# A change to a kernel

A Trainium2 kernel in raw Bass. Each change is traced through the code before it is run; then its result is given, and at the end why.

## The inputs

From the reference program:

~~~python
D_MODEL = 2048
BATCH = 1
SEQ = 256
DEPTH = 1
DEC_BATCH = 8
DEC_SEQ = 8
PAST_LEN = 2048
PAGE_SIZE = 128
E_A = D_MODEL // 2
HA = 4
DA = E_A // HA
CHUNK = 128
HB = 4
E_B = D_MODEL // 2
DV = E_B // HB
DK = DV // 2
K_B = HB * DK
GATE_RANK = 16
GATE_TAU = 16.0
GLA_CHUNK = 16
PLE_DIM = 256
EPS = 1e-6
SPLIT_SIZES = (E_A, E_A, E_A, K_B, K_B, E_B, E_B, GATE_RANK, D_MODEL, D_MODEL)
N_IN = sum(SPLIT_SIZES)
kernel_name = "hybrid_gmlp_gla_gated_merge_step"
_drawn_inputs = setup_inputs
def setup_inputs(seed: int = 0) -> dict:
    key = jax.random.key(seed)
    ks = jax.random.split(key, 20)
    f32 = jnp.float32
    nrm = lambda k, shape, scale: jax.random.normal(k, shape, f32) * scale
    return {
        "x_prompt": nrm(ks[0], (BATCH, SEQ, D_MODEL), 1.0),
        "x_sample": nrm(ks[1], (DEC_BATCH, DEC_SEQ, D_MODEL), 1.0),
        "p_prompt": nrm(ks[2], (DEPTH, BATCH, SEQ, PLE_DIM), 1.0),
        "p_sample": nrm(ks[3], (DEPTH, DEC_BATCH, DEC_SEQ, PLE_DIM), 1.0),
        "state_gla": nrm(ks[4], (DEPTH, DEC_BATCH, HB, DK, DV), 0.5),
        "g_pre": 1.0 + nrm(ks[5], (DEPTH, D_MODEL), 0.05),
        "w_in": nrm(ks[6], (DEPTH, D_MODEL, N_IN), D_MODEL ** -0.5),
        "g_v": 1.0 + nrm(ks[7], (DEPTH, E_A), 0.05),
        "w_s": nrm(ks[8], (DEPTH, HA, CHUNK, CHUNK), CHUNK ** -0.5),
        "b_s": 1.0 + nrm(ks[9], (DEPTH, HA, CHUNK), 0.1),
        "w_a2": nrm(ks[10], (DEPTH, GATE_RANK, K_B), GATE_RANK ** -0.5),
        "b_a": nrm(ks[11], (DEPTH, K_B), 0.1),
        "g_o": 1.0 + nrm(ks[12], (DEPTH, HB, DV), 0.05),
        "w_pa": nrm(ks[13], (DEPTH, E_A, D_MODEL), E_A ** -0.5),
        "w_pb": nrm(ks[14], (DEPTH, E_B, D_MODEL), E_B ** -0.5),
        "w_o": nrm(ks[15], (DEPTH, D_MODEL, D_MODEL), D_MODEL ** -0.5),
        "g_post": 1.0 + nrm(ks[16], (DEPTH, D_MODEL), 0.05),
        "w_pg": nrm(ks[17], (DEPTH, D_MODEL, D_MODEL), D_MODEL ** -0.5),
        "w_pe": nrm(ks[18], (DEPTH, PLE_DIM, D_MODEL), PLE_DIM ** -0.5),
    }
def setup_inputs(seed=0):
    import zlib
    import numpy as np
    out = dict(_drawn_inputs(seed))
    spreads = {}
    factors = {}
    for name, (base, spread) in spreads.items():
        noise = np.random.default_rng([zlib.crc32(name.encode()), seed]).standard_normal(out[name].shape)
        drawn = base * np.exp(spread * noise) if base else spread * noise
        out[name] = __import__('jax').numpy.asarray(drawn.astype(out[name].dtype))
    for name, factor in factors.items():
        out[name] = (out[name] * factor).astype(out[name].dtype)
    return out
~~~

## The kernel

This version passes the check below. Parts that the changes do not touch are left out, as marked.

~~~python
from contextlib import ExitStack, contextmanager
import concourse.bass as bass
import numpy as np
from concourse import mybir
F32, F32R, I32 = mybir.dt.float32, mybir.dt.float32r, mybir.dt.int32
ACT = mybir.ActivationFunctionType
ALU = mybir.AluOpType
P = 128
D = 2048
SEQ, CHUNK = 256, 128
DEC_B, DEC_L = 8, 8
DEC = DEC_B * DEC_L
T = SEQ + DEC
EA = EB = D // 2
HA, HB = 4, 4
WAVE = 4
DV, DK = EB // HB, EB // HB // 2
RANK, TAU, EPS = 16, 16.0, 1e-6
PLE = 256
KX = D // P
KE = EA // P
UK = 8
BLK = 32
NBLK = SEQ // BLK
MID = BLK // 2 - 1
GRP = BLK // DEC_L
S_K = 0
S_Q = S_K + HB
S_V = S_Q + HB
S_ZB = S_V + KE
S_VA = S_ZB + KE
S_ZA = S_VA + KE
S_U = S_ZA + KE
S_GATE = S_U + KE
S_WO = S_GATE + 3 * KX
S_PE = S_WO + KX
S_PG = S_PE + 2
STEPS = S_PG + KX
UNITS = 2 * STEPS
C_GPRE, C_GV, C_GO, C_BA, C_GPOST, C_PARAMS = 0, KX, KX + KE, KX + 2 * KE, KX + 2 * KE + HB, 2 * KX + 2 * KE + HB
C_ID, C_ONE, C_ATT, C_ATS, C_RESET = 0, P, 2 * P, 3 * P, 3 * P + DEC
C_CONSTS = C_RESET + T
class Tally:
    def __init__(self, sem, value=0):
        self.sem, self.base, self.k = sem, value, 0
    @property
    def value(self):
        return self.base + self.k
    def up(self, ins):
        ins.then_inc(self.sem, 1)
        self.k += 1
    def next(self, eng, n=1):
        self.k += n
        eng.wait_ge(self.sem, self.value)
@contextmanager
def repeat(eng, n, per):
    starts = {t: t.value for t in per}
    with eng.Fori(0, n) as i:
        for t, by in per.items():
            t.base, t.k = starts[t] + by * i, 0
        yield i
        for t, by in per.items():
            assert t.k == by, (t.sem, t.k, by)
    for t, by in per.items():
        t.base, t.k = starts[t] + by * n, 0
def build(nc, A, O):
    ctx = ExitStack()
    with ctx:
        XC = 8
        XB = KX // XC
        def sem(name):
            return ctx.enter_context(nc.semaphore(name))
        KB = 1024
        start = -(-nc.sbuf_base // 64) * 64
        SMALL = 19 * KB + 256
        total = 188 * KB + SMALL
        ctx.enter_context(nc.sbuf_tensor("arena", [P, (total + start - nc.sbuf_base + 3) // 4 + 1], F32))
        def at(name, off, shape, dtype=F32):
            assert off + int(np.prod(shape[1:])) * 4 <= total, name
            return nc.alloc_sbuf_tensor_at(name, shape, dtype, offset=start + off)
        W0, XG0, M0, Y0, X0, C0 = 0, 48 * KB, 88 * KB, 128 * KB, 168 * KB, 188 * KB
        TB = T * 4
        raw = at("w_raw", W0, [P, 4, UK, P])
        whi = at("w_hi", W0 + 16 * KB, [P, 4, UK, P], F32R)
        wlo = at("w_lo", W0 + 32 * KB, [P, 4, UK, P], F32R)
        xhi = at("x_hi", XG0, [P, KX, T], F32R)
        xlo = at("x_lo", XG0 + 20 * KB, [P, KX, T], F32R)
# ... lines 88 to 92 left out
        squares = at("squares", M0 + 2 * slot, [P, KX, T])
# ... lines 94 to 123 left out
        att_s = at("att_dec", Y0 + 16 * KB, [DEC, HB, DEC])
# ... lines 125 to 127 left out
        att0 = at("att0", Y0 + 33 * KB, [P, HB, SEQ])
        att1 = at("att1", Y0 + 37 * KB, [P, HB, P])
        wr_raw = at("w_alr_raw", Y0 + 25 * KB, [P, KX, BLK])
        wr = at("w_alr_scaled", Y0 + 27 * KB, [P, KX, BLK])
# ... lines 132 to 136 left out
        ylo = [at(n, Y0 + o * KB, [P, KE, T], F32R) for n, o in (("ya_lo", 10), ("yb_lo", 30))]
        h_sb = at("h", Y0, [P, KX, T])
        x_sb = at("x_sb", X0, [P, KX, T])
        v_sb = at("v_b", X0, [P, KE, T])
        va_sb = at("v_a", X0, [P, KE, T])
        sp_sb = at("spatial", X0, [P, KE, T])
        zb_gate = at("zb_gate", X0 + 10 * KB, [P, KE, T])
        mo_sb = at("mo", X0, [P, KX, T])
        off = C0
        small = {}
        for name, shape in (("params", [P, C_PARAMS]), ("consts", [P, C_CONSTS]), ("w_s_t", [P, HA, CHUNK]),
                            ("w_s_dec", [DEC, HA, DEC]), ("b_s_sb", [P, HA, CHUNK]), ("decays", [P, HB, 2 * NBLK + 8]),
                            ("r_tok", [P, T]), ("tmp", [P, 4, T]), ("sig", [P, 2, T]), ("warm", [P, 8])):
            small[name] = at(name, off, shape)
            off += -(-int(np.prod(shape[1:])) * 4 // 32) * 32
        par, con, wst, wsb, bs = (small[n] for n in ("params", "consts", "w_s_t", "w_s_dec", "b_s_sb"))
        decays, r_tok, tmp, sig = (small[n] for n in ("decays", "r_tok", "tmp", "sig"))
        ident, ones = con[:, C_ID:C_ID + P], con[:, C_ONE:C_ONE + P]
        def col(c, i):
            return par[:, c + i:c + i + 1]
        def new_tokens(x):
            return x[:, :, SEQ:T].rearrange("p h (b t) -> p b h t", t=DEC_L)
        bank = [ctx.enter_context(nc.psum_tensor(f"bank{b}", [P, 512], F32)) for b in range(8)]
        VT_STEPS = (4, 4, 8, 8, 8, 8)
        OP_BANKS = ((6, 7), (2, 3))
        PE_BANKS = ((4, 5, 6, 7), (0, 1, 2, 3), (4, 5, 6, 7), (0, 1, 2, 3))
        VAT_BANKS = ((2, 3), (6, 7), (2, 3))
        O_NORM = tuple(S_ZA + 5 + 2 * h for h in range(HB))
        D64, D128, DDEC = NBLK, NBLK + 4, NBLK + 5
        PG_BANKS = (4, 5, 6, 7)
        Q_BANKS = (6, 7, 0, 1)
        NORM_BANK = 3
        x_loaded = [sem(f"x_loaded{c}") for c in range(XC)]
        x_first, w_first = sem("x_first_loaded"), sem("w_first_loaded")
        hi_first, lo_first = sem("w_first_hi"), sem("w_first_lo")
        par_loaded, consts_loaded, alrw_loaded = sem("par_loaded"), sem("consts_loaded"), sem("alrw_loaded")
        raw_loaded = [sem(f"raw_loaded{q}") for q in range(4)]
        hi_ready = sem("hi_ready")
        lo_ready = sem("lo_ready")
# ... lines 176 to 178 left out
        x_rounded, x_split = sem("x_rounded"), sem("x_split")
        alr_done, alr_ready = sem("alr_done"), sem("alr_ready")
        tables_loaded = sem("tables_loaded")
        squared = sem("squared")
        sq_ready = sem("sq_ready")
# ... lines 184 to 191 left out
        att_zeroed, att_done, att_masked = sem("att_zeroed"), sem("att_done"), sem("att_masked")
# ... lines 193 to 222 left out
        @block.sync
        def _(sp):
            def load_x(c):
                sp.dma_start(x_sb[:, XB * c:XB * c + XB, :], A["x_t"][:, XB * c:XB * c + XB, :])\
                  .then_inc(x_loaded[c], 16)
            def load_unit(u):
                sp.dma_start(raw[:, u % 4], A["w_units"][u]).then_inc(raw_loaded[u % 4], 16)
            sp.dma_start(x_sb[:, 0:1, :], A["x_t"][:, 0:1, :]).then_inc(x_first, 16)
            sp.dma_start(par[:, :], A["params"]).then_inc(par_loaded, 16)
            sp.dma_start(x_sb[:, 1:2, :], A["x_t"][:, 1:2, :]).then_inc(x_loaded[0], 16)
            for c in range(1, 4):
                load_x(c)
                load_unit(c)
            for c in range(4, XC):
                load_x(c)
            for u in range(4, 8):
                sp.wait_ge(lo_ready, u - 3)
                load_unit(u)
                if u == 5:
                    for dst, name in ((con, "consts"), (wa2, "w_a2_rows"), (wst, "w_s_t"), (wsb, "w_s_dec"),
                                      (bs, "b_s_rows")):
                        sp.dma_start(dst[:], A[name]).then_inc(consts_loaded, 16)
            with sp.Fori(2, UNITS // 4) as i:
                for q in range(4):
                    sp.wait_ge(lo_ready, 4 * i + (q - 3))
                    sp.dma_start(raw[:, q], A["w_units"][4 * i + q]).then_inc(raw_loaded[q], 16)
        @block.scalar
        def _(act):
            sig_t, m_full_t, out_t = Tally(sig_done), Tally(m_full), Tally(out_ready)
            def copy_o_prompt(n):
                act.wait_ge(op_done, n + 1)
                for c in range(2):
                    i = 4 * n + 2 * c
                    act.activation(o_sb[:, i:i + 2, 0:SEQ],
                                   bank[OP_BANKS[n][c]][:, :].rearrange("p (i t) -> p i t", i=2), ACT.Copy)\
                       .then_inc(op_copied, 1)
            def split_hi(s, i=None):
                for half in range(2):
                    q = 2 * (s % 2) + half
                    turn = 16 * ((s + 2) // 2 + 1)
                    used = 2 * (s + 2) + half - 3
                    act.wait_ge(raw_loaded[q], turn if i is None else 16 * i + turn)
                    act.wait_ge(units_used, used if i is None else 4 * i + used)
                    act.activation(whi[:, q], raw[:, q], ACT.Copy).then_inc(hi_ready, 1)
            act.dma_start(raw[:, 0, 0:WAVE], A["w_units"][0][:, 0:WAVE]).then_inc(w_first, 16)
            act.dma_start(raw[:, 0, WAVE:UK], A["w_units"][0][:, WAVE:UK]).then_inc(raw_loaded[0], 16)
            act.dma_start(wr_raw[:], A["w_alr"]).then_inc(alrw_loaded, 16)
            act.wait_ge(att_zeroed, 1)
            act.activation(small["warm"][0:1, 1:2], att1[0:1, 0, 0:1], ACT.Copy).then_inc(tables_loaded, 1)
            act.wait_ge(par_loaded, 16)
            for c in range(XC):
                for k in (2 * c, 2 * c + 1):
                    if k == 0:
                        act.wait_ge(x_first, 16)
                    else:
                        act.wait_ge(x_loaded[c], 16)
                    act.activation(xhi[:, k, :], x_sb[:, k, :], ACT.Copy, scale=col(C_GPRE, k)).then_inc(x_rounded, 1)
                    if k == 0:
                        act.wait_ge(w_first, 16)
                        act.activation(whi[:, 0, 0:WAVE], raw[:, 0, 0:WAVE], ACT.Copy).then_inc(hi_first, 1)
                    if k == 1:
                        act.wait_ge(raw_loaded[0], 16)
                        act.activation(whi[:, 0, WAVE:UK], raw[:, 0, WAVE:UK], ACT.Copy).then_inc(hi_ready, 1)
                if c:
                    act.wait_ge(raw_loaded[c % 4], 16 * (c // 4 + 1))
                    if c >= 4:
                        act.wait_ge(units_used, c - 3)
                    act.activation(whi[:, c % 4], raw[:, c % 4], ACT.Copy).then_inc(hi_ready, 1)
                act.activation(squares[:, 2 * c:2 * c + 2, :], x_sb[:, 2 * c:2 * c + 2, :], ACT.Square).then_inc(squared, 1)
            def root(n, out, x):
                act.wait_ge(var_ready, n)
                act.activation(out, x, ACT.Sqrt).then_inc(r_ready, 1)
# ... lines 295 to 303 left out
            for t, s in enumerate(range(S_V, S_ZB)):
                split_hi(s)
                if t == 0:
                    act.wait_ge(spans_ready, 4)
                    act.activation(q_dec[:], cum[:], ACT.Exp, scale=1 / TAU).then_inc(exps_ready, 1)
                    act.activation(k_mid[:], q_mid[:], ACT.Exp, scale=-1 / TAU).then_inc(exps_ready, 1)
                if t == 1:
                    act.wait_ge(exps_ready, 2)
                    act.activation(q_mid[:], q_mid[:], ACT.Exp, scale=1 / TAU).then_inc(exps_ready, 1)
                    act.activation(k_dec[:], k_dec[:], ACT.Exp, scale=1 / TAU).then_inc(exps_ready, 1)
            def sigmoid(s):
                act.wait_ge(acc_read, s + 1)
                sig_t.up(act.activation(sig[:, s % 2, :], tmp[:, s % 2, :], ACT.Sigmoid))
            def copy_banks(dst, banks, rows, done):
                for c, b in enumerate(banks):
                    act.activation(dst[:, 512 * c:512 * c + 512], bank[b][0:rows, :], ACT.Copy).then_inc(done, 1)
            def load_s0(b):
                act.dma_start(s0[b][:], A["s0"][b].rearrange("h d v -> d h v")).then_inc(s0_loaded[b], 16)
            def finish(b):
                act.wait_ge(st_ready, HB * (b + 1))
                act.dma_start(O["st_dec"][b].rearrange("h d v -> d h v"), s0[b][:]).then_inc(s0_stored[b], 16)
            for t, s in enumerate(range(S_ZB, S_VA)):
                split_hi(s)
                sigmoid(s)
                if t == 0:
# ... lines 329 to 337 left out
                    for c, dst in enumerate((att0, att1)):
                        act.activation(dst[0:64, :, 64:P], part[64 * c:64 * c + 64], ACT.Copy).then_inc(att_copied, 1)
                    act.activation(att0[:, :, P:SEQ], bank[2][:, :].rearrange("p (h t) -> p h t", h=HB), ACT.Copy)\
                       .then_inc(att_copied, 1)
# ... lines 342 to 365 left out
            def root_o(h):
                root(3 + h, r_o[:, h, :], r_o[:, h, :])
# ... lines 368 to 454 left out
            def round_h(k):
                act.wait_ge(h_full, k + 1)
                act.activation(mhi[:, k, :], h_sb[:, k, :], ACT.Copy).then_inc(h_rounded, 1)
# ... lines 458 to 472 left out
            def last_gate(s, b, i=None, used=None, at_=None):
                used = used or 2 * s + 2
                if s >= S_PG + 2:
                    n = S_PE + s - S_PG - 1
                    act.wait_ge(acc_read, n if i is None else 2 * i + n)
                act.wait_ge(units_used, used if i is None else 4 * i + used)
                sig_t.up(act.activation(sig[:, b, :], bank[at_ or b][:, 0:T], ACT.Sigmoid))
            def store(j):
                out_t.next(act)
                act.dma_start(O["y"][:, j, :], pe_out[:, j, :]).then_inc(out_stored, 16)
# ... lines 483 to 501 left out
        def _(dve):
# ... lines 503 to 507 left out
            st_t = Tally(st_ready)
            def then(ins):
                own.up(ins)
                dve.wait_ge(dve_own, own.value)
            def low(q, ready, used):
                dve.wait_ge(hi_ready, ready)
                dve.wait_ge(units_used, used)
                dve.tensor_tensor(wlo[:, q], raw[:, q], whi[:, q].bitcast(F32), ALU.subtract).then_inc(lo_ready, 1)
            def split_lo(s, i=None):
                for half in range(2):
                    u = 2 * (s + 2) + half
                    low(2 * (s % 2) + half, *((u + 1, u - 3) if i is None else (4 * i + (u + 1), 4 * i + (u - 3))))
            def sums(s, i=None, by=4):
                dve.wait_ge(units_used, 2 * s + 2 if i is None else by * i + (2 * s + 2))
            def variance(out, src, n):
                then(dve.tensor_scalar(out, src, 1.0 / n, EPS, ALU.mult, ALU.add))
                dve.reciprocal(out, out).then_inc(var_ready, 1)
            dve.wait_ge(par_loaded, 16)
            def add_squares(c):
                dve.wait_ge(squared, c + 1)
                then(dve.tensor_tensor(squares[:, 0:2, :], squares[:, 0:2, :], squares[:, 2 * c:2 * c + 2, :], ALU.add))
            for c in range(XC):
                for k in (2 * c, 2 * c + 1):
                    dve.wait_ge(x_rounded, k + 1)
                    dve.scalar_tensor_tensor(xlo[:, k, :], x_sb[:, k, :], col(C_GPRE, k), xhi[:, k, :].bitcast(F32),
                                             ALU.mult, ALU.subtract).then_inc(x_split, 1)
                    if k == 0:
                        dve.wait_ge(hi_first, 1)
                        dve.tensor_tensor(wlo[:, 0, 0:WAVE], raw[:, 0, 0:WAVE], whi[:, 0, 0:WAVE].bitcast(F32),
                                          ALU.subtract).then_inc(lo_first, 1)
                    if k == 1:
                        dve.wait_ge(hi_ready, 1)
                        dve.tensor_tensor(wlo[:, 0, WAVE:UK], raw[:, 0, WAVE:UK], whi[:, 0, WAVE:UK].bitcast(F32),
                                          ALU.subtract).then_inc(lo_ready, 1)
# ... lines 542 to 546 left out
                       .then_inc(lo_ready, 1)
                if c == 1:
                    dve.wait_ge(alrw_loaded, 16)
                    dve.wait_ge(par_loaded, 16)
                    dve.tensor_tensor(wr[:], wr_raw[:], par[:, C_GPRE:C_GPRE + KX].unsqueeze(2).to_broadcast([P, KX, BLK]),
                                      ALU.mult).then_inc(alrw_ready, 1)
                if c >= 2:
                    add_squares(c - 1)
            add_squares(XC - 1)
            dve.tensor_tensor(squares[:, 0, :], squares[:, 0, :], squares[:, 1, :], ALU.add).then_inc(sq_ready, 1)
            dve.wait_ge(consts_loaded, 16 * 5)
            r = r_tok[:, :]
            for s in range(S_K + 2, S_V):
# ... lines 560 to 602 left out
            def keep_decays():
                dve.wait_ge(exps_ready, 1)
                then(dve.tensor_copy(decays[:, :, 0:NBLK], ends))
                then(dve.tensor_tensor(decays[:, :, D64:D64 + 4], decays[:, :, 0:NBLK:2], decays[:, :, 1:NBLK:2], ALU.mult))
                own.up(dve.tensor_tensor(decays[:, :, D128:D128 + 1], decays[:, :, D64 + 2:D64 + 3],
                                         decays[:, :, D64 + 3:D64 + 4], ALU.mult))
                then(dve.tensor_copy(decays[:, :, DDEC:DDEC + DEC_B], ends_d))
            blk_k = k_dec[:, :, 0:SEQ].rearrange("p h (c t) -> p h c t", t=BLK)
            blk_q = q_dec[:, :, 0:SEQ].rearrange("p h (c t) -> p h c t", t=BLK)
            def decayed(out, x, d0, d1=None, step=1, positions=BLK):
                if d0 is None:
                    return dve.tensor_copy(out, x)
                n = 1 if d1 is None else len(range(d0, d1, step))
                by = decays[:, :, d0:(d0 + 1 if d1 is None else d1):step]
                if n == 1:
                    return dve.tensor_tensor(out, x, by.to_broadcast([P, HB, positions]), ALU.mult)
                by = by.rearrange("p h (c o) -> p h c o", o=1).to_broadcast([P, HB, n, positions])
                return dve.tensor_tensor(out, x, by, ALU.mult)
# ... lines 621 to 654 left out
            def gate_input(s, n):
                sums(s)
                if n >= 2:
                    dve.wait_ge(gate_ready, n - 1)
                acc_t.up(dve.tensor_tensor(tmp[:, s % 2, :], bank[s % 2][:, 0:T], r, ALU.mult))
            def v_to_tokens(n):
                ct, pf = n // 4, n % 4
                dst = v_t[:, ct // 4, :] if ct < SEQ // BLK else v_ts
                rows = slice(BLK * (ct % 4), BLK * (ct % 4) + BLK)
                dve.transpose(dst[rows, :].rearrange("p (i f) -> p i f", f=P)[:, :, BLK * pf:BLK * pf + BLK],
                              v_sb[BLK * pf:BLK * pf + BLK, :, BLK * ct:BLK * ct + BLK]).then_inc(vt_ready, 1)
            for t, s in enumerate(range(S_ZB, S_VA)):
                split_lo(s)
                gate_input(s, t)
                if t == 0:
                    dve.wait_ge(att_zeroed, 3)
                    dve.wait_ge(att_done, 1)
                    mask = con[:, C_ATT:C_ATT + P].bitcast(I32)
                    for c, dst in enumerate((att0, att1)):
# ... lines 674 to 694 left out
            def variance_o(h):
                dve.wait_ge(sum_done, 3)
                variance(r_o[:, h, :], bank[4 + h][:, 0:T], DV)
            def new_state(b):
                dve.wait_ge(kv_done, b + 1)
                dve.wait_ge(oq_done, b + 1)
                for h in range(HB):
                    kv = bank[4 + h][:, DV * (b % 2):DV * (b % 2) + DV]
                    st_t.up(dve.scalar_tensor_tensor(s0[b][:, h, :], s0[b][:, h, :],
                                                     decays[:, h, DDEC + b:DDEC + b + 1], kv, ALU.mult, ALU.add))
# ... lines 705 to 739 left out
            def y_low(j):
                dve.wait_ge(y_rounded, 2 * j + 1)
                dve.tensor_tensor(ylo[0][:, j, :], tmp[:, 2 + j % 2, :], yhi[0][:, j, :].bitcast(F32), ALU.subtract)\
                   .then_inc(y_split, 1)
                dve.wait_ge(y_rounded, 2 * j + 2)
                dve.scalar_tensor_tensor(ylo[1][:, j, :], o_sb[:, j, :], col(C_GO, j), yhi[1][:, j, :].bitcast(F32),
                                         ALU.mult, ALU.subtract).then_inc(y_split, 1)
# ... lines 747 to 784 left out
            def wo_sums(s, i=None, j=None):
                u = 2 * (s + 2)
                q = 2 * (s % 2)
                low(q, *((u + 1, u - 3) if i is None else (4 * i + (u + 1), 4 * i + (u - 3))))
                sums(s, i)
                acc_t.up(dve.tensor_copy(mo_sb[:, j, :], bank[s % 2][:, 0:T]))
                if s != S_WO + KX - 1:
                    low(q + 1, *((u + 2, u - 2) if i is None else (4 * i + (u + 2), 4 * i + (u - 2))))
# ... lines 793 to 806 left out
            def h_norm(k):
                dve.scalar_tensor_tensor(mo_sb[:, k, :], mo_sb[:, k, :], col(C_GPOST, k), r, ALU.mult, ALU.mult)\
                   .then_inc(hn_ready, 1)
            def h_add(k):
                if k % 4 == 0:
                    dve.wait_ge(xr_loaded[k // 4], 16)
                dve.wait_ge(hn_ready, k + 1)
                dve.tensor_tensor(h_sb[:, k, :], h_sb[:, k, :], mo_sb[:, k, :], ALU.add).then_inc(h_full, 1)
            def h_low(k):
                dve.wait_ge(h_rounded, k + 1)
                dve.tensor_tensor(mlo[:, k, :], h_sb[:, k, :], mhi[:, k, :].bitcast(F32), ALU.subtract)\
                   .then_inc(h_split, 1)
# ... lines 819 to 832 left out
            def output(j, b):
                sig_t.next(dve)
                acc_t.up(dve.tensor_tensor(tmp[:, b, :], sig[:, b, :], pe_out[:, j, :], ALU.mult))
                dve.wait_ge(acc_read, acc_t.value)
                out_t.up(dve.tensor_tensor(pe_out[:, j, :], tmp[:, b, :], h_sb[:, j, :], ALU.add))
                dve.wait_ge(out_ready, out_t.value)
# ... lines 839 to 849 left out
        def _(pool):
            own = Tally(pool_own)
            def then(ins):
                own.up(ins)
                pool.wait_ge(pool_own, own.value)
            for x in (att1, att0, att_s):
                pool.memset(x[:], 0.0).then_inc(att_zeroed, 1)
            pool.wait_ge(consts_loaded, 16 * 5)
            for w, n in ((wst, CHUNK), (wsb, DEC)):
                pool.affine_select(out=w[:], in_=w[:], compare_op=ALU.is_ge, fill=0.0, base=0,
                                   pattern=[[0, HA], [1, n]], channel_multiplier=-1).then_inc(ws_masked, 1)
            def add_squares(x, first, last):
                if first:
                    then(pool.tensor_tensor(v_sum[:, :], x, x, ALU.mult))
                else:
                    then(pool.tensor_tensor(v_sq[:, :], x, x, ALU.mult))
                    add = pool.tensor_tensor(v_sum[:, :], v_sum[:, :], v_sq[:, :], ALU.add)
                    if last:
                        add.then_inc(sq_ready, 1)
                    else:
                        then(add)
            def gate(n, out):
                pool.wait_ge(sig_done, n + 1)
                pool.tensor_tensor(out, tmp[:, n % 2, :], sig[:, n % 2, :], ALU.mult).then_inc(gate_ready, 1)
# ... lines 874 to 883 left out
            for b in range(KE):
# ... lines 885 to 888 left out
                if 1 <= b <= 2:
                    for h in (2 * b - 2, 2 * b - 1):
                        o_h = o_sb[:, 2 * h:2 * h + 2, :]
                        then(pool.tensor_tensor(o_sq[:, h], o_h, o_h, ALU.mult))
                        add = pool.tensor_tensor(o_sum[:, h, :], o_sq[:, h, 0, :], o_sq[:, h, 1, :], ALU.add)
                        add.then_inc(o_squared, 1)
                if b >= 4:
                    pool.wait_ge(sp_read, 4 * (b - 3))
# ... lines 897 to 911 left out
            then(pool.tensor_tensor(sig[:, 1, :], mo_sb[:, KX - 2, :], mo_sb[:, KX - 2, :], ALU.mult))
            pool.tensor_tensor(sig[:, 0, :], sig[:, 0, :], sig[:, 1, :], ALU.add).then_inc(sq_ready, 1)
        @block.tensor
        def _(pe):
            def product(acc, q, hi, lo, k0, first, last, used=True, wait_k=None):
                for k in range(UK):
                    if wait_k is not None:
                        pe.wait_ge(wait_k, k0 + k + 1)
                    h, l = whi[:, q, k, :], wlo[:, q, k, :]
                    pe.matmul(acc, h, hi[:, k0 + k, :], start=first and k == 0, stop=False)
                    pe.matmul(acc, h, lo[:, k0 + k, :], start=False, stop=False)
                    m = pe.matmul(acc, l, hi[:, k0 + k, :], start=False, stop=last and k == UK - 1)
                m.then_inc(units_used, 1)
            def ready(u, i=None, by=4):
                pe.wait_ge(lo_ready, u + 1 if i is None else by * i + (u + 1))
            def step(s, hi, lo, i=None, by=2, free=None, wait_k=None, acc=None):
                if free is not False:
                    n = s - 1 if free is None else free
                    pe.wait_ge(acc_read, n if i is None else by * i + n)
                acc = acc or bank[s % 2]
                for half in range(2):
                    ready(2 * s + half, i, 2 * by)
                    product(acc[:, 0:T], 2 * (s % 2) + half, hi, lo, UK * half, half == 0, half == 1,
                            wait_k=wait_k)
            def sum_partitions(acc, x):
                return pe.matmul(acc, ones, x, start=True, stop=True)
            def three(acc, h, l, hi, lo, first, last):
                pe.matmul(acc, h, hi, start=first, stop=False)
                pe.matmul(acc, h, lo, start=False, stop=False)
                return pe.matmul(acc, l, hi, start=False, stop=last)
            pe.wait_ge(att_zeroed, 1)
            for n in range(3):
                pe.matmul(bank[7][:, 0:3 * P], att1[:, 0, :], att1[:, 0:3, :].rearrange("p h t -> p (h t)"), start=True,
                          stop=True)
            def rank_parts():
                groups = P // BLK
                for k0 in range(0, KX, groups):
                    for g in range(groups):
                        m = pe.matmul(bank[4][BLK * g:BLK * (g + 1), 0:T], wr[:, k0 + g, :], x_sb[:, k0 + g, :],
                                      start=k0 == 0, stop=k0 == KX - groups)
                return m
            for c in range(XC):
                for k in (2 * c, 2 * c + 1):
                    blocks = range(WAVE * (k % 2), WAVE * (k % 2) + WAVE)
                    pe.wait_ge(x_rounded, k + 1)
                    if k == 0:
                        pe.wait_ge(hi_first, 1)
                    else:
                        pe.wait_ge(hi_ready, c + 1)
                    for n, w in enumerate(blocks):
                        pe.matmul(bank[n][:, 0:T], whi[:, c % 4, w, :], xhi[:, k, :], start=k == 0, stop=False)
                    pe.wait_ge(x_split, k + 1)
                    for n, w in enumerate(blocks):
                        pe.matmul(bank[n][:, 0:T], whi[:, c % 4, w, :], xlo[:, k, :], start=False, stop=False)
                    if k == 0:
                        pe.wait_ge(lo_first, 1)
                    else:
                        pe.wait_ge(lo_ready, c + 1)
                    for n, w in enumerate(blocks):
                        m = pe.matmul(bank[n][:, 0:T], wlo[:, c % 4, w, :], xhi[:, k, :], start=False, stop=k == KX - 1)
                m.then_inc(units_used, 1)
            pe.wait_ge(alrw_ready, 1)
            rank_parts().then_inc(alr_done, 1)
            pe.wait_ge(consts_loaded, 16 * 5)
            pe.wait_ge(sq_ready, 1)
            pe.matmul(bank[5][:, 0:T], ones, squares[:, 0, :], start=True, stop=True).then_inc(sum_done, 1)
            for s in range(S_Q, S_V):
                n = s - S_Q
# ... lines 980 to 992 left out
            def to_tokens(x, t, banks, done):
                w = P if t < 2 else DEC
                for i in range(KE):
                    m = pe.transpose(bank[banks[i // 4]][0:w, P * (i % 4):P * (i % 4) + P],
                                     x[:, i, P * t:P * t + w], ident)
                m.then_inc(done, 1)
            def stack_rows(x, banks):
                for c in range(4 * len(banks)):
                    m = pe.transpose(bank[banks[c // 4]][:, P * (c % 4):P * (c % 4) + P], x[:, P * c:P * c + P], ident)
                m.then_inc(xt_done, 1)
            def o_prompt(n):
                for c in range(4):
                    i = 4 * n + c
                    acc = bank[OP_BANKS[n][c // 2]][:, SEQ * (c % 2):SEQ * (c % 2) + SEQ]
                    v0, v1 = (v_t[:, t, P * i:P * i + P] for t in range(2))
                    pe.matmul(acc[:, 0:P], v0, att0[:, i // 2, 0:P], start=True, stop=True)
                    pe.matmul(acc[:, P:SEQ], v0, att0[:, i // 2, P:SEQ], start=True, stop=False)
                    m = pe.matmul(acc[:, P:SEQ], v1, att1[:, i // 2, :], start=False, stop=True)
                m.then_inc(op_done, 1)
# ... lines 1012 to 1189 left out
def columns():
    sizes = (EA, EA, EA, HB * DK, HB * DK, EB, EB, RANK, D, D)
    u, va, za, q, k, vb, zb, lr, ma, mb = np.cumsum((0,) + sizes[:-1]).tolist()
    order = [s + P * i for s, n in ((k, HB), (q, HB), (vb, KE), (zb, KE), (va, KE), (za, KE), (u, KE)) for i in range(n)]
    return order, lr, ma, mb
def constants():
    c = np.zeros((P, C_CONSTS), np.float32)
    c[:, C_ID:C_ID + P] = np.eye(P)
    c[:, C_ONE:C_ONE + P] = 1
    s, t = np.mgrid[0:P, 0:P]
    c[:, C_ATT:C_ATT + P] = (s // BLK == t // BLK) & (t >= s)
    s, t = np.mgrid[0:DEC, 0:DEC]
    c[:, C_ATS:C_ATS + DEC] = np.tile((s // DEC_L == t // DEC_L) & (t >= s), (P // DEC, 1))
    c[:, C_RESET:C_RESET + T] = 1
    c[:, C_RESET:C_RESET + SEQ:BLK] = 0
    c[:, C_RESET + SEQ:C_RESET + T:DEC_L] = 0
    return c
def kernel(**inputs):
# ... lines 1208 to 1210 left out
    f32 = np.float32
    def tokens_last(prompt, sample):
        x = np.concatenate([prompt.reshape(SEQ, -1), sample.reshape(DEC, -1)])
        return np.ascontiguousarray(x.reshape(T, -1, P).transpose(2, 1, 0))
    order, lr, ma, mb = columns()
    w_in, w_pa, w_pb, w_o, w_pg, w_pe = (a[n][0] for n in ("w_in", "w_pa", "w_pb", "w_o", "w_pg", "w_pe"))
    units = np.empty((UNITS, P, UK, P), f32)
    at = [0]
    def add(w, c):
        for k in range(0, w.shape[0], UK * P):
            units[at[0]] = w[k:k + UK * P, c:c + P].reshape(UK, P, P).transpose(1, 0, 2)
            at[0] += 1
    def add_wave(w, cols):
        for u in range(KX // 2):
            rows = w[2 * u * P:2 * (u + 1) * P].reshape(2, P, -1)
            for k in range(2):
                for n, c in enumerate(cols):
                    units[at[0], :, WAVE * k + n] = rows[k][:, c:c + P]
            at[0] += 1
    add_wave(w_in, order[:WAVE])
    for c in order[WAVE:]:
        add(w_in, c)
    for j in range(KX):
# ... lines 1234 to 1239 left out
    for j in range(0, KX, 4):
        units[at[0]] = w_pe[:, P * j:P * (j + 4)].reshape(2, P, 4, P).transpose(1, 2, 0, 3).reshape(P, UK, P)
        at[0] += 1
    add_wave(w_pg, [P * j for j in range(WAVE)])
    for j in range(WAVE, KX):
        add(w_pg, P * j)
    assert at[0] == UNITS
    params = np.concatenate([a[n][0].reshape(-1, P).T for n in ("g_pre", "g_v", "g_o", "b_a", "g_post")], axis=1)
    w_s = a["w_s"][0]
    w_s_dec = np.zeros((DEC, HA, DEC), f32)
    for b in range(DEC_B):
        r = slice(DEC_L * b, DEC_L * (b + 1))
        w_s_dec[r, :, r] = w_s[:, :DEC_L, :DEC_L].transpose(2, 0, 1)
    arrays = {
        "x_t": tokens_last(a["x_prompt"], a["x_sample"]),
        "p_t": tokens_last(a["p_prompt"][0], a["p_sample"][0]),
        "w_units": units,
        "w_alr": np.concatenate([w_in[:, lr:lr + RANK].reshape(KX, P, RANK).transpose(1, 0, 2),
                                 np.zeros((P, KX, BLK - RANK), f32)], axis=2),
        "params": np.ascontiguousarray(params),
        "consts": constants(),
        "w_s_t": np.ascontiguousarray(w_s.transpose(2, 0, 1)),
        "w_s_dec": w_s_dec,
# ... lines 1263 to 1268 left out
    A = {n: nc.dram_tensor(f"in_{n}", v.shape, F32, kind="ExternalInput").ap() for n, v in arrays.items()}
    O = {n: nc.dram_tensor(f"out_{n}", s, F32, kind="ExternalOutput").ap() for n, s in outs.items()}
# ... lines 1271 to 1281 left out
~~~

## The check

Each version is built for the chip and then run in the instruction-level simulator with its race detector on. The run must end, and the outputs must be finite and agree with the reference within bounds. A version can fail by a data race, a semaphore race, a deadlock, NaN or inf, wrong values, a read of memory that it has not written, or a refusal by the build. The simulator fills memory that was never written with NaN and refuses most reads of bytes that still belong to an earlier tile.

## Change 1, to the kernel above

~~~diff
--- before.py
+++ after.py
@@ -37,6 +37,7 @@
 S_PG = S_PE + 2
 STEPS = S_PG + KX
 UNITS = 2 * STEPS
+ORDER = (KX - 1, *range(KX - 1))
 C_GPRE, C_GV, C_GO, C_BA, C_GPOST, C_PARAMS = 0, KX, KX + KE, KX + 2 * KE, KX + 2 * KE + HB, 2 * KX + 2 * KE + HB
 C_ID, C_ONE, C_ATT, C_ATS, C_RESET = 0, P, 2 * P, 3 * P, 3 * P + DEC
 C_CONSTS = C_RESET + T
@@ -137,6 +138,7 @@
         ylo = [at(n, Y0 + o * KB, [P, KE, T], F32R) for n, o in (("ya_lo", 10), ("yb_lo", 30))]
         h_sb = at("h", Y0, [P, KX, T])
         x_sb = at("x_sb", X0, [P, KX, T])
+        x_last = at("x_last_and_params", X0 + (KX - 1) * TB, [P, T + C_PARAMS])
         v_sb = at("v_b", X0, [P, KE, T])
         va_sb = at("v_a", X0, [P, KE, T])
         sp_sb = at("spatial", X0, [P, KE, T])
@@ -169,7 +171,7 @@
         x_loaded = [sem(f"x_loaded{c}") for c in range(XC)]
         x_first, w_first = sem("x_first_loaded"), sem("w_first_loaded")
         hi_first, lo_first = sem("w_first_hi"), sem("w_first_lo")
-        par_loaded, consts_loaded, alrw_loaded = sem("par_loaded"), sem("consts_loaded"), sem("alrw_loaded")
+        consts_loaded, alrw_loaded = sem("consts_loaded"), sem("alrw_loaded")
         raw_loaded = [sem(f"raw_loaded{q}") for q in range(4)]
         hi_ready = sem("hi_ready")
         lo_ready = sem("lo_ready")
@@ -223,16 +225,17 @@
         @block.sync
         def _(sp):
             def load_x(c):
-                sp.dma_start(x_sb[:, XB * c:XB * c + XB, :], A["x_t"][:, XB * c:XB * c + XB, :])\
-                  .then_inc(x_loaded[c], 16)
+                tiles = slice(0, 1) if c == 0 else slice(ORDER[XB * c], ORDER[XB * c] + XB)
+                sp.dma_start(x_sb[:, tiles, :], A["x_t"][:, tiles, :]).then_inc(x_loaded[c], 16)
             def load_unit(u):
                 sp.dma_start(raw[:, u % 4], A["w_units"][u]).then_inc(raw_loaded[u % 4], 16)
-            sp.dma_start(x_sb[:, 0:1, :], A["x_t"][:, 0:1, :]).then_inc(x_first, 16)
-            sp.dma_start(par[:, :], A["params"]).then_inc(par_loaded, 16)
-            sp.dma_start(x_sb[:, 1:2, :], A["x_t"][:, 1:2, :]).then_inc(x_loaded[0], 16)
+            sp.dma_start(x_last[:], A["x_last"]).then_inc(x_first, 16)
+            load_x(0)
+            sp.dma_start(raw[:, 0, WAVE:UK], A["w_units"][0][:, WAVE:UK]).then_inc(raw_loaded[0], 16)
             for c in range(1, 4):
                 load_x(c)
                 load_unit(c)
+            sp.dma_start(wr_raw[:], A["w_alr"]).then_inc(alrw_loaded, 16)
             for c in range(4, XC):
                 load_x(c)
             for u in range(4, 8):
@@ -265,22 +268,20 @@
                     act.wait_ge(units_used, used if i is None else 4 * i + used)
                     act.activation(whi[:, q], raw[:, q], ACT.Copy).then_inc(hi_ready, 1)
             act.dma_start(raw[:, 0, 0:WAVE], A["w_units"][0][:, 0:WAVE]).then_inc(w_first, 16)
-            act.dma_start(raw[:, 0, WAVE:UK], A["w_units"][0][:, WAVE:UK]).then_inc(raw_loaded[0], 16)
-            act.dma_start(wr_raw[:], A["w_alr"]).then_inc(alrw_loaded, 16)
             act.wait_ge(att_zeroed, 1)
             act.activation(small["warm"][0:1, 1:2], att1[0:1, 0, 0:1], ACT.Copy).then_inc(tables_loaded, 1)
-            act.wait_ge(par_loaded, 16)
             for c in range(XC):
-                for k in (2 * c, 2 * c + 1):
-                    if k == 0:
+                for p in (2 * c, 2 * c + 1):
+                    k = ORDER[p]
+                    if p == 0:
                         act.wait_ge(x_first, 16)
                     else:
                         act.wait_ge(x_loaded[c], 16)
                     act.activation(xhi[:, k, :], x_sb[:, k, :], ACT.Copy, scale=col(C_GPRE, k)).then_inc(x_rounded, 1)
-                    if k == 0:
+                    if p == 0:
                         act.wait_ge(w_first, 16)
                         act.activation(whi[:, 0, 0:WAVE], raw[:, 0, 0:WAVE], ACT.Copy).then_inc(hi_first, 1)
-                    if k == 1:
+                    if p == 1:
                         act.wait_ge(raw_loaded[0], 16)
                         act.activation(whi[:, 0, WAVE:UK], raw[:, 0, WAVE:UK], ACT.Copy).then_inc(hi_ready, 1)
                 if c:
@@ -288,7 +289,11 @@
                     if c >= 4:
                         act.wait_ge(units_used, c - 3)
                     act.activation(whi[:, c % 4], raw[:, c % 4], ACT.Copy).then_inc(hi_ready, 1)
-                act.activation(squares[:, 2 * c:2 * c + 2, :], x_sb[:, 2 * c:2 * c + 2, :], ACT.Square).then_inc(squared, 1)
+                    k = ORDER[2 * c]
+                    act.activation(squares[:, k:k + 2, :], x_sb[:, k:k + 2, :], ACT.Square).then_inc(squared, 1)
+                else:
+                    for k in ORDER[0:2]:
+                        act.activation(squares[:, k, :], x_sb[:, k, :], ACT.Square).then_inc(squared, 1)
             def root(n, out, x):
                 act.wait_ge(var_ready, n)
                 act.activation(out, x, ACT.Sqrt).then_inc(r_ready, 1)
@@ -522,20 +527,23 @@
             def variance(out, src, n):
                 then(dve.tensor_scalar(out, src, 1.0 / n, EPS, ALU.mult, ALU.add))
                 dve.reciprocal(out, out).then_inc(var_ready, 1)
-            dve.wait_ge(par_loaded, 16)
             def add_squares(c):
-                dve.wait_ge(squared, c + 1)
-                then(dve.tensor_tensor(squares[:, 0:2, :], squares[:, 0:2, :], squares[:, 2 * c:2 * c + 2, :], ALU.add))
+                dve.wait_ge(squared, c + 2)
+                k = ORDER[2 * c]
+                then(dve.tensor_tensor(squares[:, k:k + 2, :], squares[:, k:k + 2, :], squares[:, k - 2:k, :], ALU.add)
+                     if c > 1 else
+                     dve.tensor_tensor(squares[:, 1, :], squares[:, 1, :], squares[:, 0, :], ALU.add))
             for c in range(XC):
-                for k in (2 * c, 2 * c + 1):
-                    dve.wait_ge(x_rounded, k + 1)
+                for p in (2 * c, 2 * c + 1):
+                    k = ORDER[p]
+                    dve.wait_ge(x_rounded, p + 1)
                     dve.scalar_tensor_tensor(xlo[:, k, :], x_sb[:, k, :], col(C_GPRE, k), xhi[:, k, :].bitcast(F32),
                                              ALU.mult, ALU.subtract).then_inc(x_split, 1)
-                    if k == 0:
+                    if p == 0:
                         dve.wait_ge(hi_first, 1)
                         dve.tensor_tensor(wlo[:, 0, 0:WAVE], raw[:, 0, 0:WAVE], whi[:, 0, 0:WAVE].bitcast(F32),
                                           ALU.subtract).then_inc(lo_first, 1)
-                    if k == 1:
+                    if p == 1:
                         dve.wait_ge(hi_ready, 1)
                         dve.tensor_tensor(wlo[:, 0, WAVE:UK], raw[:, 0, WAVE:UK], whi[:, 0, WAVE:UK].bitcast(F32),
                                           ALU.subtract).then_inc(lo_ready, 1)
@@ -547,13 +555,14 @@
                        .then_inc(lo_ready, 1)
                 if c == 1:
                     dve.wait_ge(alrw_loaded, 16)
-                    dve.wait_ge(par_loaded, 16)
+                    dve.wait_ge(x_first, 16)
                     dve.tensor_tensor(wr[:], wr_raw[:], par[:, C_GPRE:C_GPRE + KX].unsqueeze(2).to_broadcast([P, KX, BLK]),
                                       ALU.mult).then_inc(alrw_ready, 1)
                 if c >= 2:
                     add_squares(c - 1)
             add_squares(XC - 1)
-            dve.tensor_tensor(squares[:, 0, :], squares[:, 0, :], squares[:, 1, :], ALU.add).then_inc(sq_ready, 1)
+            then(dve.tensor_tensor(squares[:, KX - 1, :], squares[:, KX - 1, :], squares[:, KX - 2, :], ALU.add))
+            dve.tensor_tensor(squares[:, 0, :], squares[:, KX - 1, :], squares[:, KX - 3, :], ALU.add).then_inc(sq_ready, 1)
             dve.wait_ge(consts_loaded, 16 * 5)
             r = r_tok[:, :]
             for s in range(S_K + 2, S_V):
@@ -667,7 +676,7 @@
                 split_lo(s)
                 gate_input(s, t)
                 if t == 0:
-                    dve.wait_ge(att_zeroed, 3)
+                    dve.wait_ge(att_zeroed, 4)
                     dve.wait_ge(att_done, 1)
                     mask = con[:, C_ATT:C_ATT + P].bitcast(I32)
                     for c, dst in enumerate((att0, att1)):
@@ -852,8 +861,8 @@
             def then(ins):
                 own.up(ins)
                 pool.wait_ge(pool_own, own.value)
-            for x in (att1, att0, att_s):
-                pool.memset(x[:], 0.0).then_inc(att_zeroed, 1)
+            for x in (att1[:, 0, :], att1[:, 1:HB, :], att0[:], att_s[:]):
+                pool.memset(x, 0.0).then_inc(att_zeroed, 1)
             pool.wait_ge(consts_loaded, 16 * 5)
             for w, n in ((wst, CHUNK), (wsb, DEC)):
                 pool.affine_select(out=w[:], in_=w[:], compare_op=ALU.is_ge, fill=0.0, base=0,
@@ -940,9 +949,8 @@
                 pe.matmul(acc, h, lo, start=False, stop=False)
                 return pe.matmul(acc, l, hi, start=False, stop=last)
             pe.wait_ge(att_zeroed, 1)
-            for n in range(3):
-                pe.matmul(bank[7][:, 0:3 * P], att1[:, 0, :], att1[:, 0:3, :].rearrange("p h t -> p (h t)"), start=True,
-                          stop=True)
+            for n in range(8):
+                pe.matmul(bank[7][:, 0:P], att1[:, 0, :], att1[:, 0, :], start=True, stop=True)
             def rank_parts():
                 groups = P // BLK
                 for k0 in range(0, KX, groups):
@@ -951,24 +959,25 @@
                                       start=k0 == 0, stop=k0 == KX - groups)
                 return m
             for c in range(XC):
-                for k in (2 * c, 2 * c + 1):
-                    blocks = range(WAVE * (k % 2), WAVE * (k % 2) + WAVE)
-                    pe.wait_ge(x_rounded, k + 1)
-                    if k == 0:
+                for p in (2 * c, 2 * c + 1):
+                    k = ORDER[p]
+                    blocks = range(WAVE * (p % 2), WAVE * (p % 2) + WAVE)
+                    pe.wait_ge(x_rounded, p + 1)
+                    if p == 0:
                         pe.wait_ge(hi_first, 1)
                     else:
                         pe.wait_ge(hi_ready, c + 1)
                     for n, w in enumerate(blocks):
-                        pe.matmul(bank[n][:, 0:T], whi[:, c % 4, w, :], xhi[:, k, :], start=k == 0, stop=False)
-                    pe.wait_ge(x_split, k + 1)
+                        pe.matmul(bank[n][:, 0:T], whi[:, c % 4, w, :], xhi[:, k, :], start=p == 0, stop=False)
+                    pe.wait_ge(x_split, p + 1)
                     for n, w in enumerate(blocks):
                         pe.matmul(bank[n][:, 0:T], whi[:, c % 4, w, :], xlo[:, k, :], start=False, stop=False)
-                    if k == 0:
+                    if p == 0:
                         pe.wait_ge(lo_first, 1)
                     else:
                         pe.wait_ge(lo_ready, c + 1)
                     for n, w in enumerate(blocks):
-                        m = pe.matmul(bank[n][:, 0:T], wlo[:, c % 4, w, :], xhi[:, k, :], start=False, stop=k == KX - 1)
+                        m = pe.matmul(bank[n][:, 0:T], wlo[:, c % 4, w, :], xhi[:, k, :], start=False, stop=p == KX - 1)
                 m.then_inc(units_used, 1)
             pe.wait_ge(alrw_ready, 1)
             rank_parts().then_inc(alr_done, 1)
@@ -1220,14 +1229,14 @@
         for k in range(0, w.shape[0], UK * P):
             units[at[0]] = w[k:k + UK * P, c:c + P].reshape(UK, P, P).transpose(1, 0, 2)
             at[0] += 1
-    def add_wave(w, cols):
+    def add_wave(w, cols, tiles):
         for u in range(KX // 2):
-            rows = w[2 * u * P:2 * (u + 1) * P].reshape(2, P, -1)
             for k in range(2):
+                rows = w[P * tiles[2 * u + k]:P * (tiles[2 * u + k] + 1)]
                 for n, c in enumerate(cols):
-                    units[at[0], :, WAVE * k + n] = rows[k][:, c:c + P]
+                    units[at[0], :, WAVE * k + n] = rows[:, c:c + P]
             at[0] += 1
-    add_wave(w_in, order[:WAVE])
+    add_wave(w_in, order[:WAVE], ORDER)
     for c in order[WAVE:]:
         add(w_in, c)
     for j in range(KX):
@@ -1240,7 +1249,7 @@
     for j in range(0, KX, 4):
         units[at[0]] = w_pe[:, P * j:P * (j + 4)].reshape(2, P, 4, P).transpose(1, 2, 0, 3).reshape(P, UK, P)
         at[0] += 1
-    add_wave(w_pg, [P * j for j in range(WAVE)])
+    add_wave(w_pg, [P * j for j in range(WAVE)], range(KX))
     for j in range(WAVE, KX):
         add(w_pg, P * j)
     assert at[0] == UNITS
@@ -1250,13 +1259,14 @@
     for b in range(DEC_B):
         r = slice(DEC_L * b, DEC_L * (b + 1))
         w_s_dec[r, :, r] = w_s[:, :DEC_L, :DEC_L].transpose(2, 0, 1)
+    x_t = tokens_last(a["x_prompt"], a["x_sample"])
     arrays = {
-        "x_t": tokens_last(a["x_prompt"], a["x_sample"]),
+        "x_t": x_t,
+        "x_last": np.concatenate([x_t[:, KX - 1], params], axis=1),
         "p_t": tokens_last(a["p_prompt"][0], a["p_sample"][0]),
         "w_units": units,
         "w_alr": np.concatenate([w_in[:, lr:lr + RANK].reshape(KX, P, RANK).transpose(1, 0, 2),
                                  np.zeros((P, KX, BLK - RANK), f32)], axis=2),
-        "params": np.ascontiguousarray(params),
         "consts": constants(),
         "w_s_t": np.ascontiguousarray(w_s.transpose(2, 0, 1)),
         "w_s_dec": w_s_dec,
~~~

### Trace

1. The diff, hunk by hunk.
- `ORDER = (15, 0, 1, ..., 14)` is added at module level.
- `x_last` is an alias at `X0 + 15*TB` of shape [P, T + C_PARAMS]. The semaphore `par_loaded` is removed.
- SP: `x_first` now covers tile 15 plus params. `load_x` uses ORDER. The second half of unit 0 and `w_alr` move from the ACT queue to SP.
- ACT: the wave loop runs by `p` with `k = ORDER[p]`. Squares of the first pair become two instructions.
- DVE: `add_squares` waits and indices, the `xlo` order, the final folds, and `att_zeroed` from 3 to 4.
- Pool: four memsets instead of three.
- PE: the warm-up becomes 8 matmuls of 128 columns. The wave loop runs by `p`.
- Host: `add_wave` takes `tiles`. `x_last` replaces `params`.

2. Geometry of `x_last`. TB = 320*4 = 1280 bytes. Its start is 168 KiB + 15*1280 = 172032 + 19200 = 191232. Tile 15 ends at 192512 = 188 KiB = C0. "params" is the first entry of the `small` tuple, so it sits at C0. C_PARAMS = 32 + 16 + 4 = 52, or 208 bytes, inside its 224-byte slot. So columns 320 to 371 of `x_last` are exactly `par`. The host side is `np.concatenate([x_t[:, KX - 1], params], axis=1)`: [128, 320] beside [128, 52] gives [128, 372], matching the destination. All columns of `par` and of `x_sb[:, 15]` are written by this one DMA.

3. Is every x tile loaded once? `load_x(0)` takes slice(0, 1). For c = 1, ORDER[2] = 1, so tiles 1 and 2. For c = 4, ORDER[8] = 7, so 7 and 8. For c = 7, ORDER[14] = 13, so 13 and 14. With tile 15 in `x_last` that makes 16, without overlap. Each `x_loaded[c]` receives 16 once.

4. ACT waits against tiles. p = 0 (k = 15) waits `x_first` 16 and reads tile 15 and `col(C_GPRE, 15)`, both from that DMA. p = 1 (k = 0) waits `x_loaded[0]`. At c = 3, p = 6 and 7 give k = 5 and 6, and `load_x(3)` loaded slice(5, 7). At c = 7, k = 13 and 14. The removed `act.wait_ge(par_loaded, 16)` is replaced by `act.wait_ge(x_first, 16)` ahead of the first `col` read.

5. DVE loses its leading `par_loaded` wait. Who orders its `col(C_GPRE, k)` read? `dve.wait_ge(x_rounded, p + 1)` follows an ACT instruction that itself followed `x_first`, so the DMA precedes the read. The `wr` product also waits `x_first` directly.

6. Moved DMAs. The half load of unit 0 on SP still increments `raw_loaded[0]` by 16. `load_unit(4)` adds the second 16 only after `lo_ready` 1, which follows the reads of slot 0. ACT's c = 4 wait is 32, which only both can reach. `w_first` is its own semaphore. Could the moved `w_alr` load hang DVE at c = 1? SP issues it before its first wait (`lo_ready, u - 3` at u = 4), so nothing DVE produces is required. `wr_raw` occupies Y0+25 to Y0+27 KiB; `att0` and `att1` occupy Y0+33 to Y0+39 KiB, so no overlap arises.

7. Weight order. `add_wave(w_in, order[:WAVE], ORDER)` puts tile ORDER[2u+k] at `WAVE * k + n`. PE at position p uses slot c % 4, blocks from WAVE*(p % 2), and `xhi[:, ORDER[p]]`. At p = 0, unit 0 blocks 0 to 3 hold rows of tile 15 against x tile 15. At p = 9, unit 4, blocks 4 to 7, tile 8 against x tile 8. At p = 15, unit 7, tile 14. `w_pg` keeps `range(KX)`, the natural order. Numpy shapes are rows[:, c:c+P] = [128, 128] into [128, 128].

8. Accumulation flags. `start=p == 0` comes with the first matmul in each of banks 0 to 3, and `stop=p == KX - 1` with the last. Keying on k would have put start second; the code keys on p. The waits `x_rounded, p + 1` and `x_split, p + 1` count in the same p order that ACT and DVE produce.

9. Squares. ACT: c = 0 writes squares[15] (squared = 1) and squares[0] (2); each later c writes tiles 2c-1 and 2c (squared = c+2). DVE `add_squares(1)` waits 3, k = 1, and evaluates only the else branch: sq[1] += sq[0]. c = 2 waits 4: sq[3:5] += sq[1:3]. c = 4 waits 6: sq[7:9] += sq[5:7]. c = 7 waits 9: sq[13:15] += sq[11:13]. Now sq[13] = odd tiles 1 to 13 plus tile 0, and sq[14] = even tiles 2 to 14. Then sq[15] += sq[14], and sq[0] = sq[15] + sq[13]. All 16 tiles count once.

10. Ordering of these. The Trainium skill's Vector engine page says a DRAIN does not make a same-engine read-after-write safe, so each dependent pair needs a wait. Every `add_squares` goes through `then`, and the new fold into sq[15] does too; the last add therefore sees both operands landed. PE reads sq[0] after `sq_ready`. All squares reads still precede that increment or are PE's own, so later reuse keeps its guard. The extra `then` raises `own` by one, and Tally tracks it. Total `squared` rises from 8 to 9; printed waits on it are only those in `add_squares`.

11. Memsets. Increments are: 1 att1 head 0, 2 att1 heads 1 to 3, 3 att0, 4 att_s. ACT's warm copy reads `att1[0:1, 0, 0:1]` after 1. PE after `att_zeroed` 1 now reads only `att1[:, 0, :]` in both operands, so the smaller first memset suffices; the old `att1[:, 0:3, :]` read is gone. DVE waits 4. Suppose an unseen consumer kept 3: that would still cover att1 and att0, though this cannot be read from the page. Bank 7 output is 128 fp32 columns, within a bank, with start and stop set on each.

12. PE's `rank_parts` uses natural k for `wr` and `x_sb`. By then x_rounded 16 has been waited for, so all tiles, tile 15 included, are present. `w_alr` is unpermuted, which matches. The later `step` calls use `xhi` by natural k and `add` in natural order.

13. Left-out lines (DVE 542 to 546, ACT 329 to 337 and others) are not decided here; the diff does not touch them.

14. Weighing. No fault was found. The riskiest new access is the read of `par` through the `x_last` alias with `par_loaded` gone. It is closed by `act.wait_ge(x_first, 16)` before the first scaled copy and by the exact address match at 188 KiB. Next is the `att1` warm-up read, closed by its narrowing to head 0. The forecast is a pass.

Verdict before the run: it passes the check (chance of passing: 94 in 100).

### Result

The version read memory that it had not written, or went out of bounds.

~~~text
RuntimeError: Attempt to read data for sbuf tensor x_sb_112 (id: 70) accessed memory that's potentially conflicting with
  - x_last_and_params_113 (line 81, 
~~~

## Trying a fix

The message, cut after "(line 81,", says that a read through `x_sb_112` met bytes held by `x_last_and_params_113`; line 81 belongs to the latter. SP writes tile 15 and the parameters through `x_last`. At p = 0 ACT waits `x_first`, then reads `x_sb[:, 15, :]`. Offset 191232 is right and the wait is enough, but the bytes were written under another tensor, and the simulator keeps that owner. The added alias and its DMA set this off. `par` has the same slip at 192512. The repair has to give writer and readers one tensor: one allocation over 16*320 + 52 columns, with `x_sb`, `x_last` and `par` as views. This mends all readers, `rank_parts` included, and keeps the single DMA; swapping tensors at each tile 15 read would touch every engine's loop.

~~~diff
--- before.py
+++ after.py
@@ -138,6 +138,7 @@
         ylo = [at(n, Y0 + o * KB, [P, KE, T], F32R) for n, o in (("ya_lo", 10), ("yb_lo", 30))]
         h_sb = at("h", Y0, [P, KX, T])
-        x_sb = at("x_sb", X0, [P, KX, T])
-        x_last = at("x_last_and_params", X0 + (KX - 1) * TB, [P, T + C_PARAMS])
+        x_all = at("x_and_params", X0, [P, KX * T + C_PARAMS])
+        x_sb = x_all[:, 0:KX * T].rearrange("p (k t) -> p k t", t=T)
+        x_last = x_all[:, (KX - 1) * T:KX * T + C_PARAMS]
         v_sb = at("v_b", X0, [P, KE, T])
         va_sb = at("v_a", X0, [P, KE, T])
@@ -154,4 +155,5 @@
         par, con, wst, wsb, bs = (small[n] for n in ("params", "consts", "w_s_t", "w_s_dec", "b_s_sb"))
         decays, r_tok, tmp, sig = (small[n] for n in ("decays", "r_tok", "tmp", "sig"))
+        par = x_all[:, KX * T:KX * T + C_PARAMS]
         ident, ones = con[:, C_ID:C_ID + P], con[:, C_ONE:C_ONE + P]
         def col(c, i):
@@ -230,5 +232,5 @@
             def load_unit(u):
                 sp.dma_start(raw[:, u % 4], A["w_units"][u]).then_inc(raw_loaded[u % 4], 16)
-            sp.dma_start(x_last[:], A["x_last"]).then_inc(x_first, 16)
+            sp.dma_start(x_last, A["x_last"]).then_inc(x_first, 16)
             load_x(0)
             sp.dma_start(raw[:, 0, WAVE:UK], A["w_units"][0][:, WAVE:UK]).then_inc(raw_loaded[0], 16)
~~~

Tile 15 and the parameters are now written and read under one tensor at unchanged addresses, and the unused `params` allocation still reserves its slot, so no later offset moves. Semaphore counts stay. The risk is that `par` is read after `zb_gate` and `mo_sb` overwrite the x part of the same tensor; this holds if ownership is kept by byte. A left-out line could also need a tensor handle where a view now stands. Chance of passing: 82 in 100.

The patched version passed the check.

The pass confirms that one covering tensor, read through views, satisfies the check; it was not run on a chip. Since addresses, transfers, waits and arithmetic stay the same, the patch only quiets the check. It gives up no overlap and keeps change 1's single transfer. The cause's "would touch every engine's loop" is too wide: in the printed code ACT, DVE and PE read tile 15, and Pool does not. No other printed place needs mending.

## Why change 1 failed

The simulator tracks which named tensor last wrote each byte and refuses most reads of those bytes under another tensor's name. The check states part of this rule; the message and the repair that passed show it for live aliases. Before change 1, separate DMAs wrote `x_sb` and `par` under the names that were read.

Only the checker objects. The addresses coincide, and the reads follow `x_first` at 16, the full DMA increment that the Trainium skill's DMA page says means all data landed.

The trace in hindsight. Step 2 went wrong. It proved that columns 320 to 371 "are exactly `par`" and treated equal addresses as sufficient, with no question about the name that wrote them. Step 4 repeated it: "reads tile 15 and `col(C_GPRE, 15)`, both from that DMA". So did step 5 for DVE and step 12 for `rank_parts`, where k0 + g reaches 15. Step 14 even called the read of `par` through the alias the riskiest access and closed it with `act.wait_ge(x_first, 16)` and "the exact address match at 188 KiB". A wait orders the access but does not change which tensor owns the bytes.

The printed code showed it: after change 1, no printed instruction writes `x_sb[:, 15, :]` or `par` under those names before they are read. `load_x` covers tiles 0 to 14 only, as step 3 itself counted. The check's stated refusal of bytes that still belong to an earlier tile does not spell out this case of two live aliases, but it was reason enough to doubt these reads. The patched version keeps the address match and the wait of steps 2 and 4, and adds the common tensor that they left out.

To carry over. When a change writes bytes through one tensor that are read through another tensor at the same addresses, check each later read for the name under which its bytes were last written, as well as for address and wait. This checker refuses most reads through a tensor that did not write the bytes, even where the addresses match; views of the tensor that wrote them are accepted.
